# A change to a kernel

A Trainium2 kernel in Tile. Each change is traced through the code before it is run; then its result is given, and at the end why.

## The inputs

From the reference program:

~~~python
D_MODEL = 1024
BATCH = 1
SEQ = 512
DEPTH = 1
GRID_W = 64
CTX_LEN = 256
MIX_WIDTH = D_MODEL
RWKV_WIDTH = MIX_WIDTH // 2
HEAD_SIZE = 64
RWKV_HEADS = RWKV_WIDTH // HEAD_SIZE
FNET_WIDTH = MIX_WIDTH - RWKV_WIDTH
FNET_GROUPS = 8
FNET_GROUP_W = FNET_WIDTH // FNET_GROUPS
DECAY_LORA = 64
ICLR_LORA = 64
GATE_LORA = 128
N_DIR = 2
SHIFT_WIDTH = 3 * RWKV_WIDTH + N_DIR * (DECAY_LORA + ICLR_LORA + GATE_LORA)
IN_WIDTH = SHIFT_WIDTH + FNET_WIDTH
N_EXPERTS = 32
TOP_K = 4
D_FF = D_MODEL
SWIGLU_LIMIT = 7.0
SWIGLU_ALPHA = 1.702
EXPERT_BLOCK = 128
DEEPNORM_ALPHA = (2.0 * DEPTH) ** 0.25
DEEPNORM_BETA = (8.0 * DEPTH) ** -0.25
LN_EPS = 1e-5
GN_EPS = 64e-5
DEPTH_2 = 2
HEAD_DIM = 64
Q_BLOCK = 128
ROPE_THETA = 10000.0
EPS = 1e-6
NSA_HEADS = 8
NSA_KV_GROUPS = 2
NSA_CMP_LEN = 32
NSA_CMP_STRIDE = 16
NSA_CMP_HIDDEN = 128
NSA_SEL_LEN = 64
NSA_SEL_TOPK = 16
NSA_WINDOW = 512
FORCE_SCORE = 1e9
NSA_WIDTH = NSA_HEADS * HEAD_DIM
NSA_KV_WIDTH = NSA_KV_GROUPS * HEAD_DIM
def setup_inputs(seed=0):
    out = dict(first_inputs(seed))
    for name, value in second_inputs(seed + 1).items():
        if name != "x":
            out[name + "_2"] = value
    return out
def setup_inputs(seed=0):
    import zlib
    import numpy as np
    out = dict(_drawn_inputs(seed))
    spreads = {}
    factors = {'c_ctx': 2.88,
     'b_ada': 3.591,
     'w2_decay': 8.0,
     'a0': 3.39,
     'a2_iclr': 3.948,
     'r_k': 7.457,
     'k_k': 5.135,
     'k_a': 5.708,
     'gn_g': 8.0,
     'gn_b': 8.0,
     'b_fno': 8.0,
     'b_router': 8.0,
     'b1': 8.0,
     'b2': 8.0,
     'norm_g_2': 3.075,
     'mem_norm_g_2': 8.0,
     'nsa_q_norm_2': 8.0,
     'nsa_k_norm_2': 8.0,
     'cmp_pe_k_2': 8.0,
     'cmp_pe_v_2': 4.24,
     'fox_q_norm_2': 8.0,
     'fox_k_norm_2': 8.0,
     'mem_q_norm_2': 8.0,
     'mem_k_norm_2': 8.0}
    for name, (base, spread) in spreads.items():
        noise = np.random.default_rng([zlib.crc32(name.encode()), seed]).standard_normal(out[name].shape)
        drawn = base * np.exp(spread * noise) if base else spread * noise
        out[name] = __import__('jax').numpy.asarray(drawn.astype(out[name].dtype))
    for name, factor in factors.items():
        out[name] = (out[name] * factor).astype(out[name].dtype)
    return out
~~~

## The kernel

This version passes the check below. Parts that the changes do not touch are left out, as marked.

~~~python
from contextlib import ExitStack
import numpy as np
import concourse.bass as bass
import concourse.tile as tile
from concourse import mybir
from concourse.masks import make_identity
F = mybir.dt.float32
R = mybir.dt.float32r
I32 = mybir.dt.int32
AF = mybir.ActivationFunctionType
OP = mybir.AluOpType
AX = mybir.AxisListType
PSUM = bass.MemoryType.PSUM
# ... lines 14 to 18 left out
def consts1():
    T, C = 512, 64
# ... lines 21 to 56 left out
    at = [(round(x[0], 6), j, i, x[1]) if isinstance(x, tuple) else (0, j, i, x) for j, l in enumerate(lists) for i, x in enumerate(l)]
# ... lines 58 to 66 left out
        def f():
            if j == 0:
                loads[0]()
            if j + 1 < len(loads):
                loads[j + 1]()
            parts[j]()
        return f
    return [step(j) for j in range(len(parts))]
class Blk1:
    def __init__(self, tc, ins, ctx, ident, ones, ps, dram):
        self.tc, self.nc, self.i, self.ps, self.dram = tc, tc.nc, ins, ps, dram
        self.ident, self.ones, self.ctx = ident, ones, ctx
        self.c = ctx.enter_context(tc.tile_pool(name="f1c", bufs=1, side="right"))
    def psum(self, name="ps"):
        return self.ps.tile([128, 512], F, name=name, tag="ps", bufs=self.nps)
# ... lines 82 to 84 left out
    def params(self, tmp):
        nc, I, c = self.nc, self.i, self.c
# ... lines 87 to 106 left out
        nc.tensor.transpose(p[:, :108], rows, self.ident[:108, :108])
# ... lines 108 to 124 left out
    def mod_in(self, tmp):
        nc, I = self.nc, self.i
# ... lines 127 to 134 left out
        nc.tensor.transpose(p[:, :16], cr, self.ident[:16, :16])
        self.cc = self.c.tile([128, 8, 2], F, name="ccol")
        nc.vector.tensor_copy(self.cc, p[:, :16].rearrange("p (a k) -> p k a", a=2))
    def mod_first(self, wr, pool):
        nc, I, c = self.nc, self.i, self.c
# ... lines 140 to 144 left out
            def f():
                w = wr.tile([128, 2, 512], F, name="wada")
                nc.sync.dma_start(w, wa[k * 128:(k + 1) * 128, h * 1024:h * 1024 + 1024].rearrange("p (a n) -> p a n", n=512))
                for a in range(2):
                    q = h * 2 + a
                    nc.tensor.matmul(ps[q][32 * q:32 * q + 2], self.cc[:, k, :], w[:, a, :], start=(k == 0), stop=(k == 7), tile_position=(0, 32 * q))
            return f
        def last():
# ... lines 153 to 156 left out
            for r in range(4):
                nc.tensor.transpose(p[:, r * 128:(r + 1) * 128], mr[:, r * 128:(r + 1) * 128], self.ident)
# ... lines 159 to 168 left out
    def mod_rest(self, pool):
        nc, I = self.nc, self.i
        wa = I["w_ada"][0]
        self.modD = self.dram.tile([6, 1024], F, name="modR")
        acc, raw = {}, {}
        def load(q):
            def f():
                h, k = q // 8, q % 8
                w = raw[q] = pool.tile([128, 1024], F, name="mraw", tag="mraw", bufs=2)
                nc.sync.dma_start(w, wa[k * 128:(k + 1) * 128, 2048 + h * 1024:3072 + h * 1024])
# ... lines 179 to 212 left out
    def memory(self, pool):
        nc, I = self.nc, self.i
        M = {}
        self.memD = self.dram.tile([128, 8, 256], F, name="memD")
# ... lines 217 to 219 left out
            M["T"] = pool.tile([128, 8, 256], F, name="memT")
# ... lines 221 to 227 left out
        def turn(t, k0):
            def f():
                p = self.psum()
                for k in range(4):
                    nc.tensor.transpose(p[:, k * 128:(k + 1) * 128], M["x"][:, t, (k0 + k) * 128:(k0 + k + 1) * 128], self.ident)
                nc.scalar.activation(M["T"][:, k0:k0 + 4, t * 128:(t + 1) * 128], p.rearrange("p (k t) -> p k t", t=128), AF.Copy)
                if (t, k0) == (1, 4):
                    nc.scalar.dma_start(self.memD, M["T"])
# ... lines 236 to 250 left out
    def front(self):
        tc, nc, I, c = self.tc, self.nc, self.i, self.c
        self.x0 = self.dram.tile([512, 1024], F, name="x0D")
        with tc.tile_pool(name="fh", bufs=1) as hp, tc.tile_pool(name="ft", bufs=1) as tmp, tc.tile_pool(name="fw", bufs=2) as wp:
            hlat = [hp.tile([128, 8, 512], R, name=f"hl{j}") for j in "hl"]
            early = ExitStack()
            e1 = early.enter_context(tc.tile_pool(name="fe", bufs=1))
            hctx = [e1.tile([128, 8, 256], R, name=f"hc{j}") for j in "hl"]
            with tc.tile_pool(name="fx", bufs=1) as xp, tc.tile_pool(name="fwa", bufs=4) as wr:
# ... lines 260 to 270 left out
                for t, src in zip(gb, (I["ln0_g"], I["ln0_b"])):
                    nc.scalar.dma_start(t[0:1], src.rearrange("(a n) -> a n", a=1))
                for t in gb:
                    for a in range(2):
                        p, cs = self.psum(), slice(a * 512, (a + 1) * 512)
# ... lines 276 to 281 left out
                def turn(t):
                    def f():
                        nc.vector.tensor_scalar(xs[t], xs[t], mv[:, t, 0:1], mv[:, t, 1:2], op0=OP.subtract, op1=OP.mult)
                        for k0 in (0, 4):
                            p = self.psum()
                            for k in range(4):
                                nc.tensor.transpose(p[:, k * 128:(k + 1) * 128], xs[t][:, (k0 + k) * 128:(k0 + k + 1) * 128], self.ident)
# ... lines 289 to 297 left out
                for k in range(8):
                    for a, (s, (hh, hl)) in enumerate(((slice(0, 512), hlat), (slice(512, 768), hctx))):
# ... lines 300 to 339 left out
            def group(c0, n, ctx, evac):
                def load(j):
                    def f():
                        cs = slice(c0 + j * 128, c0 + j * 128 + 128)
                        raw = raws[c0, j] = wp.tile([128, 8, 128], F, name="wraw")
                        nc.sync.dma_start(raw, w[:, cs].rearrange("(k p) n -> p k n", p=128))
# ... lines 346 to 386 left out
            self.kD, self.knD, self.vD = [self.dram.tile([128, 6, 4, 2, 128], F, name=n) for n in ("kD", "knD", "vD")]
            self.rD = self.dram.tile([128, 4, 4, 2, 128], F, name="rD")
            self.gdD = self.dram.tile([128, 2, 512], F, name="gdD")
            self.fD = self.dram.tile([128, 4, 512], F, name="fD")
# ... lines 391 to 402 left out
                def f(j, pl, pq):
                    t = tmp.tile([128, 768], F, name="vt", tag="vt", bufs=3)
                    shift(pl, pq, ch + j, t[:, 256:768], t[:, 0:256] if ctx else None)
                    spill(dst, j, t)
# ... lines 407 to 414 left out
            def ev_f(j, pl, pq):
                t = tmp.tile([128, 512], F, name="fe", tag="sh1", bufs=2)
# ... lines 417 to 436 left out
    def norm_keys(self, pool, spill):
        nc = self.nc
        ss = pool.tile([128, 4, 768], F, name="kn")
        for hp in range(4):
            nc.scalar.activation(ss[:, hp], self.k[:, hp], AF.Square, scale=self.col("kk", hp))
            for s in (slice(0, 512), slice(512, 768)):
# ... lines 443 to 449 left out
            nc.vector.scalar_tensor_tensor(ss[:, hp], self.k[:, hp], self.col("kk", hp), ss[:, hp], op0=OP.mult, op1=OP.mult)
            spill(self.knD, hp, ss[:, hp])
    def open_wkv(self):
        tc, nc, I = self.tc, self.nc, self.i
        self.yD = [self.dram.tile([512, 512], F, name=f"yD{d}") for d in range(2)]
        self.prD = self.dram.tile([128, 4, 4, 2, 128], F, name="prD")
        self.vtD = [self.dram.tile([512, 512], F, name=f"vtD{d}") for d in range(2)]
        self.gnD = [[self.dram.tile([128, 512], F, name=f"gnD{d}{u}") for u in range(2, 5)] for d in range(2)]
        wc = self.wA = self.ctx.enter_context(tc.tile_pool(name="wA", bufs=1, side="right", reuse_waits="tile"))
# ... lines 459 to 464 stand in the diff
    def get(self, u, k):
        return self.U[u][k] if u < 6 else []
    def head(self):
        g = self.get
        return spread(g(0, "a1"), HD[0], HD[1]) + spread(g(0, "a2"), HD[2], HD[3]) + spread(g(0, "s"), HD[4], HD[5]) + spread(g(1, "a1"), HD[6], HD[7])
    def wkv(self):
        tc, nc = self.tc, self.nc
        get = self.get
        self.xa.append(self.keep(tc.tile_pool(name="xa1", bufs=1, reuse_waits="tile")))
        with tc.tile_pool(name="wB", bufs=1, reuse_waits="tile") as wc, tc.tile_pool(name="wx", bufs=2, reuse_waits="tile") as wx:
            self.wB, self.wx = wc, wx
            self.xa.append(wc)
            self.fd += [wc.tile([128, 4, 4, 64], F, name=f"fd{a}") for a in (1, 2)]
            self.xb = [wc.tile([128, 4, 128], F, name=f"xb{a}") for a in range(2)]
            for t in self.fd[1:] + self.xb:
# ... lines 480 to 489 left out
            play(*ls)
    def tt(self, name):
        return self.ttile([128, 4, 4, 64], name)
    def ttile(self, shape, name):
        j = self.ntt % (self.nt[0] + self.nt[1])
        self.ntt += 1
        if self.wB is None or j < self.nt[0]:
            return self.wA.tile(shape, F, name=name, tag="t", bufs=self.nt[0])
# ... lines 498 to 504 stand in the diff
        S = {"u": u}
        def load():
            for nm, src, on in (("k", self.kD, True), ("kn", self.knD, True), ("r", self.rD, lat)):
                if on:
                    S[nm] = self.tt(nm)
                    nc.sync.dma_start(S[nm].rearrange("p h n t -> p (h n t)"), src[:, u - (6 - src.shape[1])].rearrange("p h d t -> p (h d t)"))
        def lora(i):
            def f():
                w, src, nm = ((self.w2[0], self.lw, "sw"), (self.w2[1], self.la, "a"))[i]
                dst = S[nm] = self.tt(nm)
                for d in range(2):
                    hd = slice(d * 64, d * 64 + 64)
                    c0 = u * 128
                    cs = slice(c0, c0 + 128)
                    if d == 1:
                        c0 = 255 - c0 if u < 2 else 767 + 256 - c0
                        cs = slice(c0, c0 - 128 if c0 >= 128 else None, -1)
# ... lines 522 to 524 left out
                    for hp in range(4):
                        nc.scalar.activation(dst[:, hp, 2 * d:2 * d + 2, :].rearrange("p n t -> p (n t)"), p[:, hp * 128:(hp + 1) * 128], AF.Tanh,
                                             bias=self.hb[:, i * 8 + d * 4 + hp:i * 8 + d * 4 + hp + 1], scale=0.5)
                nc.scalar.activation(dst, dst, AF.Copy, bias=0.5, scale=0.5)
            return f
        def expo1():
            sw = S["sw"]
            c = S["c"] = self.tt("cum")
            for hp in range(4):
# ... lines 534 to 540 stand in the diff
            nc.gpsimd.tensor_copy(pcc, e1[:, :, :, 63])
        def keys1():
            a = S["a"]
            kd = S["kd"] = self.tt("kd")
            for hp in range(4):
                nc.scalar.activation(kd[:, hp], a[:, hp], AF.Identity, scale=self.col("ka", hp), bias=self.kx[:, hp:hp + 1])
            nc.gpsimd.tensor_tensor(a, a, S["kn"], op=OP.mult)
            nc.gpsimd.tensor_tensor(kd, kd, S["k"], op=OP.mult)
        def keys2():
            bk = S["bk"] = self.wA.tile([128, 4, 4, 2, 64], F, name="bk", tag="bk", bufs=1)
            nc.vector.tensor_tensor(bk[:, :, :, 0, :], S["a"], S["e2"], op=OP.mult)
            nc.vector.tensor_tensor(bk[:, :, :, 1, :], S["kd"], S["e2"], op=OP.mult)
        def keys3():
            ar = S["ar"] = self.ubuf(u, [128, 4, 2, 4, 2, 64], "ar")
            kn = S["kn"]
            for h in range(2):
                p = slice(h * 64, h * 64 + 64)
                nc.vector.tensor_tensor(ar[p, :, h, :, 0, 1:], kn[p, :, :, 1:], S["e1"][p, :, :, :63], op=OP.mult)
                nc.gpsimd.tensor_copy(ar[p, :, h, :, 0, 0], kn[p, :, :, 0])
        def keys4():
            ar, r = S["ar"], S["r"]
            for h in range(2):
                p = slice(h * 64, h * 64 + 64)
                nc.vector.tensor_tensor(ar[p, :, h, :, 1, :], r[p], S["e1"][p], op=OP.mult)
            nc.gpsimd.tensor_tensor(S["kd"], S["kd"], r, op=OP.mult)
            nc.sync.dma_start(self.prD[:, u - 2].rearrange("p h d t -> p (h d t)"), S["kd"].rearrange("p h n t -> p (h n t)"))
        def gram(hp):
            def f():
                bk, ar = S["bk"], S["ar"]
                if hp == 0:
                    S["lm"] = self.ubuf(u, [128, 2, 4, 4, 64], "lm")
                lm = S["lm"]
                w = 2 if lat else 1
                for h in range(2):
                    p = slice(h * 64, h * 64 + 64)
                    o = slice(64 - h * 64, 128 - h * 64)
# ... lines 577 to 579 left out
                    nc.vector.tensor_tensor(lm[64:128, h, hp], pg[0:64, :, 0, :], self.msk[0:64, None, 128:192].to_broadcast([64, 4, 64]), op=OP.mult)
                    mk = self.msk[64:128, :128].rearrange("p (a t) -> p a t", t=64)[:, None, 0:w, :].to_broadcast([64, 4, w, 64])
                    nc.vector.tensor_tensor(ar[o, hp, h, :, 0:w, :], pg[64:128, :, 0:w, :], mk, op=OP.mult)
                    if lat:
                        nc.vector.tensor_tensor(lm[0:64, h, hp], pg[0:64, :, 1, :], self.msk[0:64, None, 64:128].to_broadcast([64, 4, 64]), op=OP.mult)
            return f
        def move():
            lm = S["lm"]
            scr = self.dram.tile([2, 32, 32, 32], F, name="scN", tag="scN", bufs=3)
            for b in range(2):
                nc.sync.dma_start(scr[b].rearrange("c s t -> s c t"), lm[64 + 32 * b:96 + 32 * b].rearrange("p h a n t -> p (h a n) t")[:, :, 32 * b:32 * b + 32])
            N = S["N"] = self.ttile([128, 32, 32], "N")
            for a in range(2):
                nc.sync.dma_start(N[a * 64:(a + 1) * 64], scr.rearrange("b c s t -> (b c) s t"))
        def turn():
            bk = S["bk"]
            bkt = S["bkt"] = self.xa[u % 3].tile([128, 4, 4, 128], F, name="bkt", tag=f"S{4 + u % 3}", bufs=1)
            for n in range(4):
                p = self.psum()
                for hp in range(4):
                    nc.tensor.transpose(p[:, hp * 128:(hp + 1) * 128], bk[:, hp, n].rearrange("p a t -> p (a t)"), self.ident)
                nc.scalar.activation(bkt[:, n], p.rearrange("p (h c) -> p h c", c=128), AF.Copy)
        def solve(a, b):
# ... lines 603 to 613 stand in the diff
                    nc.vector.tensor_tensor(tm[:, :m, :w], Fm[:, :m, s:s + 1].to_broadcast([128, m, w]),
# ... lines 615 to 661 stand in the diff
        return self.sv[d, k]
    def chain(self, S):
        nc, wx, u = self.nc, self.wx, S["u"]
        L = {}
        def fill(d, i):
            def f():
                if (d, i) == (0, 0):
                    L["v"] = self.tt("v")
                    nc.sync.dma_start(L["v"].rearrange("p h n t -> p (h n t)"), self.vD[:, u].rearrange("p h d t -> p (h d t)"))
                p = self.psum()
                for hp in range(4):
                    nc.tensor.transpose(p[:64, hp * 128:(hp + 1) * 128], L["v"][:, hp, 2 * d + i, :], self.ident)
                pv = p[:64].rearrange("p (a h i) -> p a h i", a=4, h=2)
                sv = self.slab(d, 2 * u + i)
                nc.scalar.activation(sv[64:128, :, 0, :], pv[:, :, 0, :], AF.Copy)
                nc.scalar.activation(sv[0:64, :, 1, :], pv[:, :, 1, :], AF.Copy)
                uv = wx.tile([128, 4, 2, 64], F, name="uv", tag=f"uv{d}", bufs=2)
                nc.scalar.activation(uv[64:128], pv, AF.Copy)
                L[d, i] = (sv, uv)
# ... lines 681 to 683 left out
                if u == 0 and i == 0:
                    nc.gpsimd.memset(sv[0:64, :, 0, :], 0.0)
                    nc.gpsimd.memset(sv[64:128, :, 1, :], 0.0)
            return f
        def X(d, i):
            def f():
                n = 2 * d + i
                sv, uv = L[d, i]
                ar = S["ar"]
                px = self.psum()
                for hp in range(4):
                    for h in range(2):
                        nc.tensor.matmul(px[h * 64:h * 64 + 64, hp * 64:hp * 64 + 64], ar[:, hp, h, n, 0, :], sv[:, hp, h, :], start=True, stop=True)
# ... lines 697 to 700 left out
                if (u, i) != (5, 1):
                    ps = L["ps", d] = wx.tile([128, 4, 64], F, name="pst", tag="pst", bufs=2)
                    for h in range(2):
                        r = slice(h * 64, h * 64 + 64)
                        nc.gpsimd.tensor_tensor(ps[r], sv[r, :, h, :], S["pc"][r, :, n:n + 1].to_broadcast([64, 4, 64]), op=OP.mult)
            return f
        def V(d, i):
            def f():
                n = 2 * d + i
                sv, uv = L[d, i]
                pu = self.psum()
                for hp in range(4):
                    nc.tensor.matmul(pu[:64, hp * 128:(hp + 1) * 128], S["fd"][:, hp, n, :], L["xb", d][:, hp, :], start=True, stop=True)
                puv = pu[:64].rearrange("p (a h i) -> p a h i", a=4, h=2)
                nc.scalar.activation(uv[0:64, 0:2], puv[:, 0:2], AF.Copy)
                nc.vector.tensor_copy(uv[0:64, 2:4], puv[:, 2:4])
            return f
        def St(d, i):
            def f():
                n = 2 * d + i
                sv, uv = L[d, i]
# ... lines 722 to 730 left out
                for h in range(2):
                    r = slice(h * 64, h * 64 + 64)
                    nc.vector.tensor_tensor(sn[r, :, h, :], t2[r], L["ps", d][r], op=OP.add)
            return f
        def Y(d, i):
            def f():
# ... lines 737 to 739 left out
                sv, uv = L[d, i]
                py = self.psum()
                for hp in range(4):
                    for h in range(2):
                        q = (hp * 2 + h) * 64
                        nc.tensor.matmul(py[:64, q:q + 64], S["ar"][:, hp, h, n, 1, :], sv[:, hp, h, :], start=True, stop=False)
                        nc.tensor.matmul(py[:64, q:q + 64], S["lm"][0:64, h, hp, n, :], uv[0:64, hp, h, :], start=False, stop=True)
# ... lines 747 to 753 left out
        nc, I = self.nc, self.i
# ... lines 755 to 771 left out
    def fourier(self):
        nc, X = self.nc, self.X
        def first():
            cw = X["cw"] = self.tt("cw").rearrange("p h a (b c) -> p h (a b c)", b=1).rearrange("p h (s e) -> p h s e", s=2)
            nc.gpsimd.memset(cw, 0.0)
            for s in range(2):
                p = self.psum()
                nc.tensor.matmul(p[:64], X["dfc"][:, s * 64:(s + 1) * 64], X["wf"], start=True, stop=True)
                pv = p[:64].rearrange("p (c a e) -> p c a e", a=2, e=64)
                for a in range(2):
                    nc.scalar.activation(cw[a * 64:(a + 1) * 64, :, s, a * 64:(a + 1) * 64], pv[:, :, a, :], AF.Copy)
            self.fo = [self.xa[a].tile([128, 4, 512], R, name="fo" + "hl"[a], tag=f"S{4 + a}", bufs=1) for a in range(2)]
        def second(t, c2):
            def f():
# ... lines 786 to 789 left out
                pv = p.rearrange("p (j s e) -> p j s e", j=2, s=2)
                if c2 == 0:
                    X["z", t] = self.ttile([128, 2, 512], "zf")
                for s in range(2):
                    nc.scalar.activation(X["z", t][:, s, c2 * 256:c2 * 256 + 256].rearrange("p (j e) -> p j e", j=2), pv[:, :, s], AF.Copy)
            return f
        def third(ch, s):
            def f():
# ... lines 798 to 802 left out
                q = slice(0, 257) if s == 0 else slice(257, 512)
# ... lines 804 to 821 left out
        nc, I, X = self.nc, self.i, self.X
# ... lines 823 to 833 left out
    def gn(self, u, room, small, done):
# ... lines 835 to 842 left out
        def load(d):
            def f():
                Z["y", d], Z["q", d], Z["v", d], Z["p", d] = room(d)
                nc.sync.dma_start(Z["y", d], self.yD[d][r0:r0 + 128, :])
                nc.sync.dma_start(Z["v", d], self.vtD[d][r0:r0 + 128, :])
                nc.sync.dma_start(Z["p", d].rearrange("p (h t) -> p h t", t=128), self.prD[:, u - 2, :, d, :])
                if d == 0:
                    Z["s"] = small.tile([128, 2, 8], F, name="gns", tag="gns", bufs=2)
            return f
        def mean(d):
            def f():
                m = Z["m", d] = small.tile([128, 8], F, name="gnm", tag="gnm", bufs=2)
                nc.vector.tensor_reduce(m, hd(Z["y", d]), axis=AX.X, op=OP.add)
                nc.vector.tensor_scalar(m, m, -1.0 / 64, None, op0=OP.mult)
                nc.gpsimd.tensor_tensor(hd(Z["y", d]), hd(Z["y", d]), bc(m), op=OP.add)
                nc.scalar.activation(Z["q", d], Z["y", d], AF.Square)
            return f
        def bonus(d):
            def f():
                p = self.psum()
                for hp in range(4):
                    nc.tensor.matmul(p[:, 0:8], Z["p", d][:, hp * 128:(hp + 1) * 128], X["rk"][:, d, hp, :], start=hp == 0, stop=hp == 3)
                b = small.tile([128, 8], F, name="gnb", tag="gnb", bufs=2)
                nc.scalar.activation(b, p[:, 0:8], AF.Copy)
                nc.gpsimd.tensor_tensor(hd(Z["v", d]), hd(Z["v", d]), bc(b), op=OP.mult)
                nc.gpsimd.tensor_tensor(Z["v", d], Z["v", d], X["gb"], op=OP.add)
            return f
        def var(d):
            def f():
                nc.vector.tensor_reduce(Z["s"][:, d], hd(Z["q", d]), axis=AX.X, op=OP.add)
                if d == 1:
                    self.rsqrt(Z["s"].rearrange("p d h -> p (d h)"), 64, 64e-5, small)
            return f
        def gate(d):
            def f():
                p = Z["g", d] = self.psum()
                nc.tensor.matmul(p, X["gd"][:, d, r0:r0 + 128], X["g2"][:, d, :], start=True, stop=True)
                y = Z["y", d]
                nc.vector.tensor_tensor(hd(y), hd(y), bc(Z["s"][:, d]), op=OP.mult)
                nc.gpsimd.tensor_tensor(y, y, X["gg"], op=OP.mult)
            return f
        def last(d):
            def f():
                y = Z["y", d]
                nc.vector.tensor_tensor(y, y, Z["v", d], op=OP.add)
                nc.vector.tensor_tensor(y, y, Z["g", d], op=OP.mult)
                done(d, y)
            return f
        return [load(0), load(1)], [s(d) for s in (mean, bonus, var, gate, last) for d in D]
    def gn_pieces(self):
        nc, X = self.nc, self.X
        big = {}
        def room(u, d):
            if u == 3:
                a, b = [self.ttile([128, 2, 512], n) for n in ("gna", "gnb")]
# ... lines 898 to 903 left out
        us = [self.gn(u, lambda d, u=u: room(u, d), self.wx, lambda d, y, u=u: nc.scalar.dma_start(self.gnD[d][u - 2], y)) for u in range(2, 5)]
# ... lines 905 to 911 left out
    def gn_end(self, pool, oh, ol, spare):
        nc, I, X = self.nc, self.i, self.X
# ... lines 914 to 919 left out
        def room(d):
# ... lines 921 to 924 left out
        loads, body = self.gn(5, room, pool, keep)
# ... lines 926 to 937 left out
        def turn(t):
            def f():
                a, b = get(0, t + 2), get(1, 5 - t)
                p = self.psum()
                for hp in range(4):
                    cs = slice(hp * 128, (hp + 1) * 128)
                    nc.tensor.matmul(p[:, cs], a[:, cs], self.ident, start=True, stop=False)
                    nc.tensor.matmul(p[:, cs], b[:, cs], rev, start=False, stop=True)
                v = p.rearrange("p (k t) -> p k t", t=128)
                ts = slice(t * 128, (t + 1) * 128)
# ... lines 948 to 951 left out
    def output(self, rw, gn, W, pool, h2, hT, setup, each):
        nc, I = self.nc, self.i
# ... lines 954 to 973 left out
        self.x1 = self.dram.tile([512, 1024], F, name="x1D")
        order = (1, 2, 0, 3)
        st = {t: pool.tile([128, 2, 6], F, name=f"ost{t}") for t in range(4)}
        def mm(p, t, kk, w, first, last):
            ts = slice(t * 128, (t + 1) * 128)
# ... lines 979 to 984 left out
        def half(t, p, c2):
            cs = slice(c2 * 512, (c2 + 1) * 512)
# ... lines 987 to 1035 left out
    def finish(self, t, xa, st, rows, pool, h2, hT):
# ... lines 1037 to 1047 left out
        for k0 in (0, 4):
            cs = slice(k0 * 128, k0 * 128 + 512)
            nc.vector.tensor_tensor(h[:, cs], xh[:, cs], rows["G"][:, cs], op=OP.mult)
            nc.vector.tensor_tensor(h[:, cs], h[:, cs], rows["B"][:, cs], op=OP.add)
        def turn():
            for k0 in (0, 4):
                p = self.psum()
                for k in range(4):
                    nc.tensor.transpose(p[:, k * 128:(k + 1) * 128], h[:, (k0 + k) * 128:(k0 + k + 1) * 128], self.ident)
# ... lines 1057 to 1075 left out
    two = []
# ... lines 1077 to 1096 left out
        self.tiles, self.n, self.split = tiles, n, split
class Weights:
# ... lines 1099 to 1113 left out
    def split(self, raw, room=None):
        nc = self.nc
        raw, n = raw
        hi, lo = room or [self.par.tile([128, self.kn, 512], R, name="w" + a) for a in ("hi", "lo")]
# ... lines 1118 to 1171 left out
class Moe:
    def __init__(self, tc, ins, ctx, ident, ones, W, ps, dram, small):
        self.tc, self.nc, self.i, self.W, self.ps, self.dram = tc, tc.nc, ins, W, ps, dram
        self.ident, self.ones = ident, ones
        E = ctx.enter_context
# ... lines 1177 to 1180 left out
    def psum(self, name="ps"):
        return self.ps.tile([128, 512], F, name=name, tag="ps", bufs=self.nps)
    def consts(self):
        nc, I, c = self.nc, self.i, self.c
# ... lines 1185 to 1204 left out
    def consts2(self, pool):
        nc, I, c = self.nc, self.i, self.c
# ... lines 1207 to 1214 left out
        for a in range(2):
            t = pool.tile([128, 1024], F, name="mb1r", tag="fxh", bufs=2)
            s = slice(a * 1024, (a + 1) * 1024)
            p = slice(a * 64, a * 64 + 32)
# ... lines 1219 to 1232 left out
    def route_first(self, ixf):
        nc, c, tt = self.nc, self.c, self.t
        T = 4
        e0 = tt.tile([128, 4, T], F, name="e0")
        nc.vector.tensor_scalar(e0, ixf, 0.0, None, op0=OP.is_equal)
        s0, b0 = tt.tile([128, T], F, name="s0"), tt.tile([128, T], F, name="b0")
# ... lines 1239 to 1266 left out
    def route(self):
        nc, c, tt = self.nc, self.c, self.t
        T, E = 4, 32
# ... lines 1270 to 1273 left out
        ixf = tt.tile([128, 4, T], F, name="ixf")
# ... lines 1275 to 1278 left out
        eq = tt.tile([128, T, E], F, name="eq")
        sel = tt.tile([128, T, E], F, name="sel")
        nc.vector.tensor_tensor(sel, oh[:, 0], oh[:, 1], op=OP.add)
        nc.vector.tensor_tensor(eq, oh[:, 2], oh[:, 3], op=OP.add)
        nc.vector.tensor_tensor(sel, sel, eq, op=OP.add)
        pc = self.psum()
        all_ = tt.tile([128, E], F, name="selall")
        nc.vector.tensor_reduce(all_, sel.rearrange("p t e -> p e t"), axis=AX.X, op=OP.add)
        nc.tensor.matmul(pc[:, :E], self.ones, all_, start=True, stop=True)
        cnt = tt.tile([128, E], F, name="cnt")
        nc.vector.tensor_copy(cnt, pc[:, :E])
        key = tt.tile([128, E], F, name="key")
        nc.vector.tensor_tensor(key, cnt, self.first, op=OP.add)
        own = tt.tile([32, 1], F, name="own")
        tmp = tt.tile([32, E], F, name="rtmp")
        tm2 = tt.tile([32, E], F, name="rtm2")
        nc.vector.tensor_tensor(tmp, key[:32], self.ident[:32, :32], op=OP.mult)
# ... lines 1296 to 1300 left out
        rank = tt.tile([32, 1], F, name="rank")
        nc.vector.tensor_reduce(rank, tmp, axis=AX.X, op=OP.add)
        perm = tt.tile([32, E], F, name="perm")
# ... lines 1304 to 1306 left out
        dr = tt.tile([32, E], F, name="drank")
        nc.vector.tensor_scalar(dr, self.ident[:32, :32], rank, None, op0=OP.mult)
        cc = tt.tile([32, 1], F, name="ccol")
# ... lines 1310 to 1319 left out
        rrow = tt.tile([128, E], F, name="rrow")
        nc.vector.tensor_copy(rrow, po[:, 2 * E:3 * E])
        ohr = c.tile([128, 4, T, E], F, name="ohr")
        rk = tt.tile([128, 4, T], F, name="rk")
        big = tt.tile([128, 4, T, E], F, name="bigt")
# ... lines 1325 to 1328 left out
        selr = tt.tile([128, T, E], F, name="selr")
# ... lines 1330 to 1333 left out
        before = tt.tile([128, T, E], F, name="selb")
# ... lines 1335 to 1348 left out
    def choice(self):
        nc, c = self.nc, self.c
        mv = self.later[1]
        T = 4
# ... lines 1353 to 1360 left out
    def gates(self):
        nc, c, x_, gt = self.nc, self.c, self.x, self.gt
        ohr = self.later[2]
        T, E = 4, 32
# ... lines 1365 to 1374 left out
    def gate_sums(self):
        nc, c, x_, gt = self.nc, self.c, self.x, self.gt
        oh = self.later[0]
        T, E = 4, 32
# ... lines 1379 to 1384 left out
        for t in range(T):
            nc.tensor.transpose(p[:E, t * 128:(t + 1) * 128], G[:, t, :], self.ident)
# ... lines 1387 to 1397 left out
    def hots(self, r0, n, start, two, posm=None):
# ... lines 1399 to 1437 left out
    def transposed(self, src, n, x, k0):
# ... lines 1439 to 1441 left out
        for k in range(n):
            nc.tensor.transpose(p[:, k * m:(k + 1) * m], src[:m, k * 128:(k + 1) * 128], self.ident[:m, :m])
# ... lines 1444 to 1523 left out
    def experts(self, hD, x1, gt2):
        nc, x_, c, I = self.nc, self.x, self.c, self.i
# ... lines 1526 to 1550 left out
        def unpack(r):
            xs[r] = []
            for x, (_, _, m) in zip(xg[r], blocks(r)):
# ... lines 1554 to 1557 left out
        def up(r, cc):
# ... lines 1559 to 1564 left out
            for k0 in range(0, 8, kn):
                w = self.W.next()
                for p, xx in zip(ps, x):
# ... lines 1568 to 1577 left out
        def down(r, cc):
# ... lines 1579 to 1583 left out
            for k0 in range(0, 8, kn):
                w = self.W.next()
                for p, a in zip(ps, acts[r]):
# ... lines 1587 to 1599 left out
            for p, yy, (b, _, m) in zip(ps, y, bl):
# ... lines 1601 to 1603 left out
            def f():
                a = self.acc[t]
                nc.gpsimd.tensor_tensor(a, a, fin["gt"], op=OP.mult)
                nc.vector.scalar_tensor_tensor(a, fin[t], ALPHA, a, op0=OP.mult, op1=OP.add)
# ... lines 1608 to 1618 left out
        def collect(ys, cc, end, ot):
# ... lines 1620 to 1624 left out
            cs = slice(cc * 512, (cc + 1) * 512)
# ... lines 1626 to 1650 left out
        at = [[] for _ in every]
        tiles, rows, unp = [], [], {0: -1}
# ... lines 1653 to 1685 left out
        for n, (g, (a, r, cc)) in enumerate(every):
# ... lines 1687 to 1706 left out
            if a == 1 and r == [q for b, q, h in order(g) if (b, h) == (1, cc)][-1]:
                ready = [(y, b) for r in g for y, (b, _, _) in zip(ys[r, cc], blocks(r))]
# ... lines 1709 to 1715 left out
        nc, c, I = self.nc, self.c, self.i
# ... lines 1717 to 1726 left out
        tc, nc, x_, c, I = self.tc, self.nc, self.x, self.c, self.i
# ... lines 1728 to 1801 left out
            def f():
                p = self.psum()
                s = slice(cc * 512, (cc + 1) * 512)
                nc.tensor.matmul(p, self.GT[:, t * 128:(t + 1) * 128], b2[:, s], start=True, stop=True)
                nc.vector.tensor_tensor(self.acc[t][:, s], self.acc[t][:, s], p, op=OP.add)
# ... lines 1807 to 1818 left out
    def run(self, acc, x1, gt2):
        self.acc = acc
        with self.tc.tile_pool(name="mx", bufs=2, reuse_waits="tile") as self.x:
# ... lines 1822 to 1829 left out
def consts2():
    T = 512
# ... lines 1832 to 1845 left out
    sel = np.zeros((128, 128), np.float32)
# ... lines 1847 to 1853 left out
def merge(main, fill):
    out, a, b, j = [], 0.0, 0.0, 0
    tm, tf = sum(c for c, _ in main) or 1.0, sum(c for c, _ in fill) or 1.0
    for c, f in main:
        out.append((c, f))
        a += c
        while j < len(fill) and b / tf <= a / tm - 1e-9:
            out.append(fill[j])
            b += fill[j][0]
            j += 1
    return out + fill[j:]
class Blk2:
    def __init__(self, tc, ins, ctx, ident, ones, W, dram, xa, memD, memg):
        self.tc, self.nc, self.i, self.W, self.dram = tc, tc.nc, ins, W, dram
        self.ident, self.ones = ident, ones
        E = ctx.enter_context
# ... lines 1870 to 1876 left out
        nc, I, c = self.nc, self.i, self.b1
# ... lines 1878 to 1885 left out
        self.sel = load("sel", [128, 128], I["c_sel"])
    def small(self, l):
        nc, I, c = self.nc, self.i, self.b1
# ... lines 1889 to 1899 left out
        I = self.i
# ... lines 1901 to 1925 left out
    def psum(self, tag, bufs):
        return self.ps.tile([128, 512], F, name="ps" + tag, tag=tag, bufs=bufs)
    def tr_ps(self):
        return self.psum("t", 1)
    def S(self, n, name, dt=F, shape=(4, 512)):
# ... lines 1931 to 1938 left out
    def gemm(self, x, tiles, evac, kch=8, n=512):
# ... lines 1940 to 1968 left out
        nc.vector.tensor_tensor(lo, v, hi.bitcast(F), op=OP.subtract)
# ... lines 1970 to 1996 left out
    def q_pair(self, src, bufs=4):
# ... lines 1998 to 2020 left out
        nc.vector.tensor_tensor(kl, p, kh.bitcast(F), op=OP.subtract)
# ... lines 2022 to 2074 left out
            def f():
                st[i]["pT"] = b2.tile([128, 512], F, name="pT", tag="pT", bufs=2)
                self.exps(st[i]["pT"], st[i]["p"], (i + 1) * 128, i % 2)
            return f
        def C(i):
            def f():
                if i == 0:
                    H["po"] = self.psum("o", 1)
                po, (_, _, v, _, _, done) = H["po"], get()
                for j in range(i + 1):
                    nc.tensor.matmul(po[:, i * 64:i * 64 + 64], st[i]["pT"][:, j * 128:(j + 1) * 128], v(j),
                                     start=(j == 0), stop=(j == i))
                if i == 3:
                    done(po[:, :256].rearrange("p (i d) -> p i d", d=64), H["d"])
# ... lines 2089 to 2103 left out
            def f():
                if t % 2 == 0:
                    xn[t // 2] = self.S(places[t // 2], "xn", shape=(2, 1024))
                self.x[t] = self.x_tile(t)
                r = xn[t // 2][:, t % 2]
                nm[t] = self.norm(xs(t), r, r, self.grow, *self.x[t])
# ... lines 2110 to 2129 left out
            def f():
                x = M["x"][:, k].rearrange("p (t n) -> p t n", n=128)
                g = self.memg[:, l * 8 + k:l * 8 + k + 1]
                hi, lo = (p[:, :, k] for p in M["p"])
                nc.scalar.activation(hi, x, AF.Copy, scale=g)
                nc.vector.scalar_tensor_tensor(lo, x, g, hi.bitcast(F), op0=OP.mult, op1=OP.subtract)
# ... lines 2136 to 2151 left out
            def f():
                if t == 0:
                    self.rsqrt(M["ss"][:, 0:2].rearrange("p t h -> p (t h)"), 128)
                zv = M["km"][:, t, :].rearrange("p (h d) -> p h d", d=128)
                nc.vector.tensor_tensor(zv, zv, self.bc(M["ss"][:, t, :], 4, 128), op=OP.mult)
                nc.gpsimd.tensor_tensor(zv, zv, self.gm[:, 1, None, :].to_broadcast([128, 4, 128]), op=OP.mult)
            return f
        def tr(h):
            def f():
                p = self.tr_ps()
                for a in range(2):
                    for t in range(2):
                        nc.tensor.transpose(p[:, a * 256 + t * 128:a * 256 + (t + 1) * 128], M["km"][:, t, (h + a) * 128:(h + a + 1) * 128], self.ident)
                nc.scalar.activation(M["kv"][:, h // 2, :], p, AF.Copy)
# ... lines 2166 to 2169 left out
        nc, I, b2 = self.nc, self.i, self.b2
# ... lines 2171 to 2204 left out
    def layer(self, l, dst):
        nc, I, b1, b2 = self.nc, self.i, self.b1, self.b2
# ... lines 2207 to 2216 left out
            def f(t):
                if t == 0:
                    z[key] = self.S(n, key)
                return z[key][:, t, :]
            return f
        def to_sb(key, n, sums=None):
            s = slot(key, n)
            def f(t, p):
                d = s(t)
                nc.scalar.activation(d, p, AF.Copy)
                if sums is not None:
                    c0, heads, hd = sums
                    if t == 0:
                        z["ss" + key] = self.ss(key, heads)
                    self.sums(t, p, c0, heads, hd, z["ss" + key])
# ... lines 2232 to 2234 left out
            def f(t, p):
                d = s(t)
                nc.scalar.activation(d, p, AF.Tanh, scale=0.5)
                nc.vector.scalar_tensor_tensor(d, d, 1.0, p, op0=OP.add, op1=OP.mult)
# ... lines 2239 to 2245 left out
            def f(t):
                def g():
                    zv = z[key][:, t, :].rearrange("p (h d) -> p h d", d=d)
                    nc.vector.tensor_tensor(zv, zv, self.bc(z["ss" + key][:, t, :], heads, d), op=OP.mult)
                    nc.gpsimd.tensor_tensor(zv, zv, gain[:, None, :].to_broadcast([128, heads, d]), op=OP.mult)
                return (0.1, g)
# ... lines 2252 to 2254 left out
                def f(t, p):
                    us = z["u"][:, t, c * 512:(c + 1) * 512]
                    g = z[key][:, t, :]
                    if first:
                        nc.vector.scalar_tensor_tensor(us, g, 1.0, p, op0=OP.add, op1=OP.mult)
                    else:
                        nc.vector.scalar_tensor_tensor(g, g, 1.0, p, op0=OP.add, op1=OP.mult)
                        nc.gpsimd.tensor_tensor(us, us, g, op=OP.add)
# ... lines 2263 to 2265 left out
            def f(t):
                def g():
                    if t == 0:
                        z[key + "h"], z[key + "l"] = self.S(nh, key + "h", R), self.S(nl, key + "l", R)
                    ts = slice(t * 128, (t + 1) * 128)
                    self.tr_split(z[key][:, t, :], z[key + "h"][:, :, ts], z[key + "l"][:, :, ts])
                return (0.5, g)
# ... lines 2273 to 2275 left out
        one = self.gemm(xt, T4, to_sb("mq", 1, (0, 4, 128))) + merge(scaled("mq", 4, 128, gm[:, 0]), self.gemm(xt, T4, silu2("om", 2)))
# ... lines 2277 to 2299 left out
                def f():
                    st[i]["pT"] = b2.tile([128, 512], F, name="pT", tag="pT", bufs=2)
                    self.exps(st[i]["pT"], st[i]["p"], 256, i % 2)
                return f
            def C(i):
                def f():
                    po = self.psum("o", 1)
                    for j in range(2):
                        nc.tensor.matmul(po[:, :128], st[i]["pT"][:, j * 128:(j + 1) * 128], vm[:, j, hs], start=(j == 0), stop=(j == 1))
                    d = st[i]["d"][:, 0:1]
                    nc.vector.reciprocal(d, d)
                    o = z["om"][:, i, hs]
                    nc.vector.scalar_tensor_tensor(o, po[:, :128], d, o, op0=OP.mult, op1=OP.mult)
# ... lines 2313 to 2352 left out
        self.run(merge(self.pipeline(sum([mem_head(h) for h in range(4)], [])), fill))
# ... lines 2354 to 2397 left out
            def f(t):
                def g():
                    zv = z[key][:, t, c0:c0 + heads * 64].rearrange("p (h d) -> p h d", d=64)
                    nc.vector.tensor_tensor(zv, zv, self.bc(z["ss" + key][:, t, :], heads, 64), op=OP.mult)
                    self.rope_apply(zv, heads, z["tab"][:, t, :])
                return (0.1, g)
# ... lines 2404 to 2410 left out
        self.run(merge(self.pipeline(sum([fox_head(h) for h in range(8)], [])), fill))
# ... lines 2412 to 2423 left out
                def f():
                    p = self.tr_ps()
                    nc.tensor.transpose(p[:, :66], z["fl"][:66, wi, 2 * j:2 * j + 2, :].rearrange("p m d -> p (m d)"), self.ident[:66, :66])
                    st[j] = b2.tile([128, 66], F, name="ft", tag="ft", bufs=3)
                    nc.scalar.activation(st[j], p[:, :66], AF.Copy)
                return (0.1, f)
            def mm(j):
                def f():
                    if j == 0:
                        st["pab"] = self.psum("o", 1)
                    nc.tensor.matmul(st["pab"][:66, :256], st[j], st["w1"][:, j].rearrange("p a h -> p (a h)"), start=(j == 0), stop=(j == 7))
# ... lines 2435 to 2479 left out
        def comp_unit(g, i):
            st = {}
            def A():
# ... lines 2483 to 2487 left out
                sv = s[:, :128].rearrange("p (r n) -> p r n", n=32)
                pcx = st["p"] = b2.tile([128, 128], F, name="pcx", tag="pcx")
                pv = pcx.rearrange("p (r n) -> p r n", n=32)
# ... lines 2491 to 2512 left out
            def f():
                hd["nq", h], hd["nq", h + 1] = self.q_pair(lambda t: z["nq"][:, t, h * 64:h * 64 + 128])
# ... lines 2515 to 2553 left out
            def f():
                if h == 0:
                    up[t] = self.x_tile(t)
                self.tr_split(z["u"][:, t, h * 512:(h + 1) * 512], up[t][0][:, h * 4:h * 4 + 4], up[t][1][:, h * 4:h * 4 + 4])
            return (0.5, f)
        self.run(merge([u_tr(t, 0) for t in T4], self.gemm(parts("oa"), T4, add_u(False)("g1", 1), kch=4)))
# ... lines 2560 to 2566 left out
            def f(t, p):
                s = xres(t)[:, c * 512:(c + 1) * 512]
                nc.vector.scalar_tensor_tensor(s, p, 0.25, s, op0=OP.mult, op1=OP.add)
                if last:
                    nc.sync.dma_start(dst[t * 128:(t + 1) * 128, c * 512:(c + 1) * 512], s)
                elif c == 1:
                    nc.sync.dma_start(dst[t * 128:(t + 1) * 128, :], xres(t))
# ... lines 2574 to 2590 left out
def build(tc, i, out, stop=None, dbg=None):
    nc=tc.nc
    with ExitStack() as top:
        E=top.enter_context
        pc=E(tc.tile_pool(name="top",bufs=1))
        dr=E(tc.tile_pool(name="dr",bufs=1,space=bass.MemoryType.DRAM))
        ident=pc.tile([128,128],F,name="ident"); make_identity(nc,ident)
# ... lines 2598 to 2602 left out
        with ExitStack() as one:
# ... lines 2604 to 2614 left out
            with ps("ps2") as b.ps, tc.tile_pool(name="ho",bufs=1,reuse_waits="tile") as ho:
# ... lines 2616 to 2618 left out
                with tc.tile_pool(name="op",bufs=1,reuse_waits="tile") as op:
# ... lines 2620 to 2623 left out
                with tc.tile_pool(name="mt",bufs=1,reuse_waits="tile") as m.t:
# ... lines 2625 to 2655 left out
~~~

## The check

Each version is built for the chip and then run in the instruction-level simulator with its race detector on. The run must end, and the outputs must be finite and agree with the reference within bounds. A version can fail by a data race, a semaphore race, a deadlock, NaN or inf, wrong values, a read of memory that it has not written, or a refusal by the build. The simulator fills memory that was never written with NaN and refuses most reads of bytes that still belong to an earlier tile. Tile gives a tile its slot at its first write; tiles of one tag take their slots in the order in which the code first writes them, while other ready work may be reordered; a deadlock over slots is found when the kernel is built.

## Change 1, to the kernel above

~~~diff
--- before.py
+++ after.py
@@ -459,6 +459,9 @@
         self.wB = None
         self.fd = [wc.tile([128, 4, 4, 64], F, name="fd0")]
         nc.gpsimd.memset(self.fd[0], 0.0)
+        self.fp = wc.tile([128, 33, 32], F, name="fp")
+        nc.gpsimd.memset(self.fp, 0.0)
+        self.ft = wc.tile([128, 16, 32], F, name="ftm")
         self.sv = {}
         self.ntt = 0
         self.U = [self.unit(u) for u in range(6)]
@@ -498,7 +501,7 @@
         return self.wB.tile(shape, F, name=name, tag="t", bufs=self.nt[1])
     def ubuf(self, u, shape, name):
         return (self.wB if u % 3 else self.wA).tile(shape, F, name=name, tag=f"{name}{u % 3}", bufs=1)
-    nt = (8, 4)
+    nt = (6, 4)
     def unit(self, u):
         nc = self.nc
         lat = u >= 2
@@ -534,7 +537,7 @@
                 nc.vector.tensor_tensor_scan(c[:, hp].rearrange("p n t -> p (n t)"), self.rst, sw[:, hp].rearrange("p n t -> p (n t)"), 0.0, OP.mult, OP.add)
         def expo2():
             c = S["c"]
-            e1, e2 = S["e1"], S["e2"] = self.tt("e1"), self.tt("e2")
+            e1, e2 = S["e1"], S["e2"] = S["sw"], c
             nc.scalar.activation(e1, c, AF.Exp, scale=-KAP)
             nc.scalar.activation(e2, c, AF.Exp, scale=KAP)
             pcc = S["pc"] = self.wA.tile([128, 4, 4], F, name="pcc", tag="pcc", bufs=4)
@@ -603,11 +606,10 @@
             def f():
                 N = S["N"]
                 if a == 0:
-                    room = self.ttile([128, 2, 16, 32], "Fm")
-                    S["F"], S["T"] = room[:, 0], room[:, 1]
+                    S["F"], S["T"] = self.fp[:, 1:33:2], self.ft
                     nc.gpsimd.memset(S["F"], 0.0)
                     for j in range(2):
-                        nc.gpsimd.memset(S["F"][j * 64:(j + 1) * 64].rearrange("p s t -> p (s t)")[:, j::34], 1.0)
+                        nc.gpsimd.memset(self.fp[j * 64:(j + 1) * 64].rearrange("p s t -> p (s t)")[:, 32 + j:32 + j + 15 * 66 + 1:66], 1.0)
                 Fm, tm = S["F"], S["T"]
                 for s in range(a, min(b, 31)):
                     w, m = 31 - s, s // 2 + 1
@@ -615,47 +617,55 @@
                                             N[:, s:s + 1, s + 1:].to_broadcast([128, m, w]), op=OP.mult)
                     nc.vector.tensor_tensor(Fm[:, :m, s + 1:], Fm[:, :m, s + 1:], tm[:, :m, :w], op=OP.add)
             return f
-        def back():
-            Fm = S["F"]
-            re = S["re"] = self.ttile([128, 32, 32], "re")
-            fe = S["fe"] = self.ttile([128, 32, 32], "fe")
-            for a in range(2):
-                nc.vector.tensor_copy(re[32:64].rearrange("p t (i a) -> p a i t", a=2)[:, a], Fm[a * 64:a * 64 + 32])
-            scf = self.dram.tile([2, 32, 32, 32], F, name="scF", tag="scF", bufs=3)
-            sce = self.dram.tile([32, 32, 32], F, name="scE", tag="scE", bufs=3)
-            for a in range(2):
-                nc.sync.dma_start(scf.rearrange("b c (i a) t -> a (b c) i t", a=2)[a], Fm[a * 64:(a + 1) * 64])
-            nc.sync.dma_start(sce, re[32:64])
-            nc.sync.dma_start(fe[0:32], scf[1].rearrange("c s t -> s c t"))
-            nc.sync.dma_start(fe[64:96], sce.rearrange("c a b -> a c b"))
-            fd = S["fd"] = self.fd[u % 3]
-            for b in range(2):
-                for h in range(2):
-                    q = h * 64 + 32 * b
-                    nc.sync.dma_start(fd[q:q + 32, :, :, 32 * b:32 * b + 32].rearrange("p a n t -> p (a n) t"),
-                                      scf[b, h * 16:h * 16 + 16].rearrange("c s t -> s c t"))
+        def back(g):
+            def f():
+                if g == 0:
+                    S["fd"], S["f1"] = self.fd[u % 3], self.ttile([32, 32, 32], "f1")
+                p = self.psum()
+                for j in range(8):
+                    t = 8 * g + j
+                    for a in range(2):
+                        nc.tensor.matmul(p[0:32, j * 64:j * 64 + 64], self.fp[:, 1 - a:33 - a, t], self.ident[:, a * 64:a * 64 + 64], start=a == 0, stop=a == 1)
+                pv = p[0:32].rearrange("p (t b h c) -> p b h c t", b=2, h=2, c=16)
+                for b in range(2):
+                    for h in range(2):
+                        q = h * 64 + 32 * b
+                        nc.scalar.activation(S["fd"][q:q + 32].rearrange("p a n t -> p (a n) t")[:, :, 32 * b + 8 * g:32 * b + 8 * g + 8], pv[:, b, h], AF.Copy)
+                nc.scalar.activation(S["f1"][:, 8 * g:8 * g + 8, :], p[0:32].rearrange("p (t b c) -> p t b c", b=2, c=32)[:, :, 1], AF.Copy)
+            return f
+        def back0(g):
+            def f():
+                if g == 0:
+                    S["f0"] = self.ttile([128, 16, 2, 32], "f0")
+                    S["re"] = S["f0"][0:32].rearrange("p i a c -> p (i a c)").rearrange("p (c t) -> p c t", t=32)
+                p = self.psum()
+                sel = self.ident.rearrange("p (a b c) -> p a b c", a=2, b=2)[:, :, 0]
+                for j in range(8):
+                    nc.tensor.matmul(p[0:32, j * 64:j * 64 + 64].rearrange("p (a c) -> p a c", a=2), S["F"][:, 8 * g + j, :], sel, start=True, stop=True)
+                nc.scalar.activation(S["f0"][64:96, 8 * g:8 * g + 8].rearrange("p i a c -> p (i a c)"), p[0:32], AF.Copy)
+            return f
         def merge(q):
             def f():
-                re, fe, lm = S["re"], S["fe"], S["lm"].rearrange("p h a n t -> p (h a n) t")
+                re, f0, lm = S["re"], S["f0"], S["lm"].rearrange("p h a n t -> p (h a n) t")
                 p = self.psum()
                 for j in range(16):
                     c = q * 16 + j
-                    nc.tensor.matmul(p[0:32, j * 32:(j + 1) * 32], lm[64:96, c, 32:64], fe[64:96, c, :], start=True, stop=True)
-                nc.scalar.activation(re[0:32, q * 16:(q + 1) * 16], p[0:32].rearrange("p (c t) -> p c t", t=32), AF.Copy)
+                    nc.tensor.matmul(p[0:32, j * 32:(j + 1) * 32], lm[64:96, c, 32:64], f0[64:96, :, :, c].rearrange("p i a -> p (i a)"), start=True, stop=True)
+                nc.scalar.activation(re[:, q * 16:(q + 1) * 16], p[0:32].rearrange("p (c t) -> p c t", t=32), AF.Copy)
             return f
         def merge2(q):
             def f():
-                re, fe = S["re"], S["fe"]
+                re, f1 = S["re"], S["f1"]
                 p = self.psum()
                 for j in range(16):
                     c = q * 16 + j
-                    nc.tensor.matmul(p[0:32, j * 32:(j + 1) * 32], re[0:32, c, :], fe[0:32, c, :], start=True, stop=True)
+                    nc.tensor.matmul(p[0:32, j * 32:(j + 1) * 32], re[:, c, :], f1[:, :, c], start=True, stop=True)
                 nc.scalar.activation(S["fd"][q * 64:q * 64 + 32, :, :, 32:64], p[0:32].rearrange("p (a n t) -> p a n t", n=4, t=32), AF.Copy)
             return f
         a2 = [keys2, keys3] + ([keys4] if lat else []) + [gram(q) for q in range(4)] + [move, turn]
         sv = list(range(32))
         return {"S": S, "a1": [load, lora(0), lora(1), expo1, expo2, keys1], "a2": a2,
-                "s": [solve(a, b) for a, b in zip(sv, sv[1:])], "b": [back], "m": [merge(0), merge(1), merge2(0), merge2(1)]}
+                "s": [solve(a, b) for a, b in zip(sv, sv[1:])], "b": [back0(0), back0(1)] + [back(g) for g in range(4)], "m": [merge(0), merge(1), merge2(0), merge2(1)]}
     def slab(self, d, k):
         if (d, k) not in self.sv:
             self.sv[d, k] = self.wx.tile([128, 4, 2, 64], F, name="sv", tag=f"sv{d}", bufs=2)
~~~

### Trace

1. Hunks in order.
 - `open_wkv`: adds `self.fp` [128,33,32] (4224 B per partition), zeroed on GpSimd, and `self.ft` [128,16,32] (2048 B). Both are single tiles in pool `wA`.
 - `nt`: (8, 4) becomes (6, 4), so tag "t" in `wA` loses two 4096 B slots.
 - `expo2`: `e1` is now the `sw` tile and `e2` is the `cum` tile, in place of two new tiles.
 - `solve`: `S["F"]` is `self.fp[:, 1:33:2]` and `S["T"]` is `self.ft`, both shared by all units. The ones are set through a stride of 66.
 - `back`: two DRAM scratches, their DMAs and the tiles `re`/`fe` go. `back0(0..1)` and `back(0..3)` use PE products with `ident`, PSUM tag "ps", and tiles `f0` and `f1`.
 - `merge`, `merge2`: operands become `f0[64:96, :, :, c]`, `re` (a view of `f0[0:32]`) and `f1[:, :, c]`.
 - List "b" goes from one part to six.

2. Space. `wA` gains 4224 + 2048 = 6272 B and loses 2 × 4096 = 8192 B, so it shrinks by 1920 B.
 `f0` is 16·2·32·4 = 4096 B and `f1` is 32·32·4 = 4096 B, equal to the "t" slot. Nothing grows.

3. `expo2` in place. Is `c` destroyed before `e1` is formed?
 `nc.scalar.activation(e1, c, ...)` comes first, and `activation(e2, c, ...)` with `e2 = c` follows it on the same tiles. Tile tracks the write-after-read.
 Does anything printed still need raw `sw`? The scan in `expo1` is its only reader, and that precedes. `keys2`, `keys3` and `keys4` read only `e1` and `e2`. The `pcc` copy reads `e1` after its write. The aliasing holds.

4. Initial ones. Flat index of `F[i, t]` in `fp` is (1+2i)·32 + t = 32 + 64i + t. A unit diagonal for row s = 2i+j is t = 2i+j, giving 32 + j + 66i.
 The slice runs from 32+j in steps of 66 with stop 32+j+991. That makes i = 0..15, last index 1022+j, below 1056. Sixteen elements, as before.
 `memset(S["F"])` touches only odd slots. Even slots 0, 2, ..., 32 keep the zeros from `open_wkv`, and `solve` writes only through `Fm`, so they stay zero.

5. `back` operands. For a = 0, `fp[:, 1:33, t]` gives row s from slot 1+s: even s reads F[s/2], odd s reads a zero slot. For a = 1, `fp[:, 0:32, t]` gives row s from slot s: odd s reads F[(s-1)/2], even s reads zero.
 `ident[:, a*64:a*64+64]` picks the partitions a·64 + (b c). The sum is out[s, (b c)] = row s = 2i+a, which is the old `scf` order "(i a)".
 Could unselected partitions poison the sum? They are multiplied by 0, and all 128 partitions of `fp` were zeroed, then hold finite F. No NaN.

6. PSUM flags. Group j writes columns 64j..64j+63 with `start=a == 0`, then `start=False`.
 The next group's start clears the bits of the whole bank in that quadrant, but only bits; the Trainium skill's PSUM page says data stays. Each group closes before the next opens, so no partial sum is lost. The last group, j = 7, ends at column 511: one bank.

7. Evacuation in `back`. "p (t b h c)": 8·2·2·16 = 512. `pv[:, b, h]` is [32, 16, 8]; the destination `fd[q:q+32]` at columns 32b+8g..+8 is [32, 16, 8], with q = h·64+32b.
 The old DMA put `scf[b, h*16:...]` as s, c, t at the same rows and columns. For g = 3, b = 1 the columns are 56..63. Start partitions are 0, 32, 64 and 96 with 32 rows. Equal.
 `f1[:, 8g:8g+8, :]` takes b = 1 as [32, 8, 32] and covers t = 0..31 over four parts.

8. `back0`. `sel` is `ident` columns a·64 + c with b = 0, shape [128, 2, 32]. With stationary `F[:, i, :]` the output is out[t, a, c] = F[a·64+c, i, t].
 `f0[64+t, i, a, c]` therefore holds row s = 2i+a of block b = 0. The old `fe[64:96]` held (t, c, s) of the same block. `f0[64:96, :, :, c]` flattened "(i a)" has steps 64 and 32, which merge to one step of 32, so it is s in order.
 Both operands in `merge` start at partition 64. g = 0 and 1 fill i = 0..15, so all is written before `merge`.

9. `merge`/`merge2`. `re` is partitions 0–31 of the `f0` tile viewed "(c t)"; the two halves are disjoint partitions of one tile. `merge(0)` and `merge(1)` write all 32 c before `merge2` reads.
 `f1[:, :, c]` is [s, t], the old `fe[0:32, c, :]`. Row groups agree at partition 0. `merge2` writes `fd[q*64:q*64+32, :, :, 32:64]`, as before.

10. Removed waits. The DMAs carried only their own data dependencies. The new ACT and PE chains are tile accesses, so Tile places their semaphores. `S["fd"]` is now set at `back(0)`, before `merge2` uses it.

11. Slots. Does six in `wA` block? In `head` `wB` is None, so all "t" tiles come from `wA`. Unit 0: k, kn, sw, a, cum, kd = 6; N is the seventh and can take k's slot, since k's last reader is in `keys1`.
 Unit 1's six then meet N of unit 0: kd of unit 1 would be the seventh live tile and waits for the solve to finish with N. The solve allocates no "t" tile now and depends on nothing of unit 1, so the wait ends. The old code had N, Fm and eight tiles over eight slots, though `sw` and `cum` were free again before `kd`.
 Next, counter 6+1+6 = 13, so `f0` and `f1` get j = 3 and 4, both `wA`. With kn, e1, a, e2, kd of unit 1 and `f0` live, `f1` waits for `keys2`/`keys3` of unit 1. Those run on VectorE and GpSimd into `bk` and `ar`, and need no new "t" tile. No cycle shows.
 A later lat unit takes k, kn, r, sw, a, cum, kd, N, f0, f1, v = 11 over 10 slots, against 14 over 12 before. The late `zf` tiles and `gna`/`gnb` also share them; their schedule is left out.

12. Sharing `fp`. Could `solve(0,1)` of unit u+1 clear F before `back(3)` of unit u is issued? If issued after, Tile orders it; if before, values are wrong.
 The lines of `wkv` that place "s", "b" and "m" are left out. `head` plays "s" only for unit 0. Solve of u+1 reads N, which `move` of "a2" makes late in that list, while `V` of chain u needs `fd` of u. That puts b(u) naturally ahead, yet no printed line fixes it.

13. Weighing. Indices, flags, partitions and space agree with the old result. The riskiest new access is the shared `fp` read by `back` beside the next unit's memset; Tile closes it when code order is b(u) then s(u+1), which is likely but unprinted. Second is slot pressure in "t". The forecast is a pass; the residual risk is wrong values, then a slot deadlock.

Verdict before the run: it passes the check (chance of passing: 75 in 100).

### Result

The version passed the check.

## Why change 1 passed

A near version failed with a data race:

~~~text
PsumBankConflict: PSUM bank conflict (core 0): PE WRITE(ps_2243) and the earlier PE WRITE(ps_2243) both use PSUM bank 7, partitions 0-31, and nothing orders them: the earlier instruction is PE instruction #939 and engine PE is only synchronized with PE instructions through #918. PSUM collision: two Tensor Engine matmuls from different row tiles (stationary operands at SBUF partitions 0 and 64, tiling mode 64x32) write the same PSUM bank quadrant (partitions 0-31 and 0-31) without ordering. The PE array runs different row tiles of one tiling mode concurrently; on trn2 this is NRT error 1004 (PSUM_COLLISION) at 4 or more fp32 columns per matmul and silently wrong sums at 1-2 columns.
[cut]
~~~

From that version to this one:

~~~diff
--- before.py
+++ after.py
@@ -626,6 +626,5 @@
                     t = 8 * g + j
                     for a in range(2):
-                        h = slice(a * 64, a * 64 + 64)
-                        nc.tensor.matmul(p[0:32, j * 64:j * 64 + 64], self.fp[h, 1 - a:33 - a, t], self.ident[h, h], start=a == 0, stop=a == 1)
+                        nc.tensor.matmul(p[0:32, j * 64:j * 64 + 64], self.fp[:, 1 - a:33 - a, t], self.ident[:, a * 64:a * 64 + 64], start=a == 0, stop=a == 1)
                 pv = p[0:32].rearrange("p (t b h c) -> p b h c t", b=2, h=2, c=16)
                 for b in range(2):
~~~

The place where it could most easily have broken is the pair of products per `j` in `back`. Both write `p[0:32, j * 64:j * 64 + 64]`, the same bank and partitions 0-31.

The near version split them by `h`: `self.fp[h, ...]` with `self.ident[h, h]`. Its stationary operands therefore started at partitions 0 and 64. The message names these two row tiles in mode 64x32, bank 7, with nothing ordering them. The pair is likely `a == 0` and `a == 1` of this loop, since the message names only `ps_2243`. The rule is in the message and on the PSUM page of the Trainium skill: different row tiles must not write one PSUM bank at the same time, and issue order on the Tensor Engine does not prevent it.

This version uses `self.fp[:, 1 - a:33 - a, t]` with `self.ident[:, a * 64:a * 64 + 64]`. Both products span all 128 rows, so no two row tiles exist to run together. The identity's zeros drop the other half. `nc.gpsimd.memset(self.fp, 0.0)` and the finite F rows keep zero times that half from giving NaN. `back0` is also full height. Within each PSUM tile, `merge` stays at partition 64 and `merge2` at 0.

On a chip. No chip run of this version is shown, and a pass in the simulator leaves that open.

The trace in hindsight. The forecast was right. Steps 5 to 9 decided it: they show that the full-height products give the old values. The row-tile conflict was never raised. Step 5 records the full-height operands but asks only about NaN, and step 6 checks only the accumulate bits and that the columns fit one bank, so the main risk closed unnoticed.

Step 3: "`keys2`, `keys3` and `keys4` read only `e1` and `e2`" is false. They also read `a`, `kd`, `kn` and `r`; none reads raw `sw`.

Step 4: "`solve` writes only through `Fm`" is false. The ones go through `self.fp`, at 32+j+66i, which is slot 1+2i, so the even slots do stay zero.

Steps 11 and 12 rest on left-out scheduling lines. The pass settles both for this build: no slot deadlock, and no harmful overlap on the shared `fp`.

To carry over. When a change splits one product into matmuls over partition halves that write the same PSUM bank and partitions, check where each stationary operand starts: different row tiles are unordered even on one engine, while full-height operands masked by zeros are not split.
